# A change to a kernel

A Trainium2 kernel in Tile. Each change is traced through the code before it is run; then its result is given, and at the end why.

## The inputs

From the reference program:

~~~python
D_MODEL = 1024
BATCH = 1
SEQ = 512
DEPTH = 1
CHUNK = 64
QBLK = 128
ATT_HEADS = 16
ATT_HEAD_DIM = 64
ATT_WIDTH = ATT_HEADS * ATT_HEAD_DIM
POOL_WINDOWS = (2, 4, 8, 16)
POOL_GROUPS = len(POOL_WINDOWS)
POOL_WIDTH = D_MODEL
POOL_GROUP_DIM = POOL_WIDTH // POOL_GROUPS
SSM_EXPAND = 2
SSM_INNER = SSM_EXPAND * D_MODEL
SSM_HEAD_DIM = 64
SSM_HEADS = SSM_INNER // SSM_HEAD_DIM
SSM_GROUPS = 4
SSM_HEADS_PER_GROUP = SSM_HEADS // SSM_GROUPS
SSM_STATE = 128
SSM_CONV = 4
SSM_CONV_DIM = SSM_INNER + 2 * SSM_GROUPS * SSM_STATE
N_BRANCHES = 3
N_EXPERTS = 16
N_EXPERT_GROUPS = 4
EXPERTS_PER_GROUP = N_EXPERTS // N_EXPERT_GROUPS
TOP_K = 2
EXPERT_DFF = 512
MOE_BLOCK = 256
DEEPNORM_ALPHA = (2 * DEPTH) ** 0.25
DEEPNORM_BETA = (8 * DEPTH) ** -0.25
LN_EPS = 1e-5
RMS_EPS = 1e-6
IN_SPLITS = (ATT_WIDTH, ATT_WIDTH, ATT_WIDTH, ATT_HEADS, POOL_WIDTH,
             SSM_INNER, SSM_CONV_DIM, SSM_HEADS, N_BRANCHES * D_MODEL)
IN_WIDTH = sum(IN_SPLITS)
~~~

The reference program's inputs, by name, type and shape:

~~~text
x: float32 [1, 512, 1024]
c: float32 [1, 1024]
w_in: float32 [1, 1024, 12336]
b_forget: float32 [1, 16]
w_attn_o: float32 [1, 1024, 1024]
w_pool: float32 [1, 4, 256, 256]
pool_scale: float32 [1, 1024]
conv_w: float32 [1, 4, 3072]
conv_b: float32 [1, 3072]
dt_bias: float32 [1, 32]
a_log: float32 [1, 32]
d_skip: float32 [1, 32]
ssm_norm_w: float32 [1, 2048]
w_ssm_o: float32 [1, 2048, 1024]
w_out: float32 [1, 1024, 1024]
w_ada: float32 [1, 1024, 6144]
b_ada: float32 [1, 6144]
ln_mix_g: float32 [1, 1024]
ln_mix_b: float32 [1, 1024]
ln_ffn_g: float32 [1, 1024]
ln_ffn_b: float32 [1, 1024]
w_router: float32 [1024, 16]
b_router: float32 [16]
w_exp_gate: float32 [1, 16, 1024, 512]
w_exp_up: float32 [1, 16, 1024, 512]
w_exp_down: float32 [1, 16, 512, 1024]
~~~

## The kernel

This version passes the check below. Parts that the changes do not touch are left out, as marked.

~~~python
import math
from contextlib import nullcontext
import concourse.bass as bass
import concourse.tile as tile
from concourse import mybir
from concourse.bass import ds, IndirectOffsetOnAxis
F32 = mybir.dt.float32
F32R = mybir.dt.float32r
BF16 = mybir.dt.bfloat16
I32 = mybir.dt.int32
AF = mybir.ActivationFunctionType
OP = mybir.AluOpType
AX = mybir.AxisListType
PSUM = bass.MemoryType.PSUM
DRAM = bass.MemoryType.DRAM
P = 128
D = 1024
S = 512
NB = S // P
KD = D // P
H = 16
G = 4
E = 16
ST = 3
ALPHA = 2.0 ** 0.25
BIG = 1e30
C_ID, C_TRI, C_STR, C_BEF, C_MASK = 0, 128, 256, 384, 512
C_SEL, C_REC, C_KEY, C_G4, C_IE, C_IOB, C_PU, C_SGN, C_TA, C_TB, C_SLOT, C_N = 640, 656, 720, 736, 740, 756, 763, 769, 770, 774, 778, 906
# ... lines 29 to 34 stand in the diff
    def dump(self, name, ap, rows=None):
        if name in self.dbg:
            d = self.dbg[name]
            self.nc.sync.dma_start(d, ap)
    def pool(self, name, space=None, side="left"):
        if space is None:
            return self.tc.tile_pool(name=name, bufs=1, side=side, reuse_waits="tile")
        return self.tc.tile_pool(name=name, bufs=1, space=space)
    def ht_tiles(self):
        return [self.HT.tile([P, 4, S], F32R, name=f"ht{g}", tag=f"ht{g}", bufs=1) for g in range(4)]
    def hs(self, k):
        t = self.ht[k // 2]
        return t[:, k % 2], t[:, 2 + k % 2]
    def mm_tile(self, name="mm"):
        return self.psum.tile([P, 512], F32, name=name, tag="mm", bufs=4)
    def aux_tile(self, name="aux"):
        return self.psum.tile([P, 512], F32, name=name, tag="aux", bufs=4)
    def split(self, hi, lo, src, eng=None):
        self.nc.scalar.copy(hi, src)
        (eng or self.nc.vector).tensor_tensor(lo, src, hi.bitcast(F32), OP.subtract)
    def weights(self, src, n=2048, parts=2):
        w = self.W
        raw = w.tile([P, 2048], F32, name="raw", tag="raw", bufs=self.w_bufs[0])
        hi = w.tile([P, 2048], F32R, name="whi", tag="whi", bufs=self.w_bufs[1])
        lo = w.tile([P, 2048], F32R, name="wlo", tag="wlo", bufs=self.w_bufs[2])
        self.nc.sync.dma_start(raw[:, :n], src)
        st = n // parts
        for i in range(parts):
            s = slice(i * st, (i + 1) * st)
            self.split(hi[:, s], lo[:, s], raw[:, s])
        return hi, lo
    def mm3(self, ps, lh, ll, rh, rl, first, last):
        mm = self.nc.tensor.matmul
        mm(ps, lh, rh, start=first, stop=False)
        mm(ps, lh, rl, start=False, stop=False)
        self.last_mm = mm(ps, ll, rh, start=False, stop=last)
    def rsqrt(self, pool, var, n, eps, scale=1.0):
        t = pool.tile([P, n], F32, name="nr_v", tag="nr_v", bufs=2)
        y = pool.tile([P, n], F32, name="nr_y", tag="nr_y", bufs=2)
        self.nc.vector.tensor_scalar(t, var, scale, eps, op0=OP.mult, op1=OP.add)
        self.last_pow = self.nc.gpsimd.tensor_tensor(y, t, self.mhalf[:, :n], OP.pow)
        return y
    def ln_stats(self, pool, x):
        v = self.nc.vector
        st = pool.tile([P, 2, 6], F32, name="bst", tag="bst", bufs=2)
        for i in range(2):
            v.bn_stats(st[:, i], x[:, i * 512:(i + 1) * 512])
        mv = pool.tile([P, 2], F32, name="bmv", tag="bmv", bufs=2)
        v.bn_aggr(mv, st)
        return mv
    def proj_t(self, wt, j, ncol=256, nk=8, act=None, k0=0, ps=None, first=True, last=True):
        hi, lo = wt
        if ps is None:
            ps = self.mm_tile()
        for k in range(nk):
            c = slice(k * ncol + j * P, k * ncol + (j + 1) * P)
            a, l = self.hs(k) if act is None else (t[k0 + k] if isinstance(t, list) else t[:, k0 + k] for t in act)
            self.mm3(ps, hi[:, c], lo[:, c], a, l, first and k == 0, last and k == nk - 1)
        return ps
    def proj_n(self, wt, b):
        hi, lo = wt
        ps = self.mm_tile()
        for k in range(KD):
            c = slice(k * 256, (k + 1) * 256)
            t = slice(b * P, (b + 1) * P)
            h, l = self.hs(k)
            self.mm3(ps[:, :256], h[:, t], l[:, t], hi[:, c], lo[:, c], k == 0, k == KD - 1)
# ... lines 102 to 104 left out
    def build(self):
        with self.pool("const") as self.K, self.pool("psum", PSUM) as self.psum, \
                self.pool("dram", DRAM) as self.dr, self.pool("big") as self.big, self.pool("w") as self.W:
            self.w_bufs = (3, 2, 2)
            self.h_d = self.dr.tile([S, D], F32, name="h_d")
            self.y_d = self.dr.tile([2 * S, D], F32, name="y_d")
# ... lines 111 to 134 left out
            self.F.release()
# ... lines 136 to 160 left out
    def prologue(self):
# ... lines 162 to 165 left out
        for b in range(NB):
            x = T.tile([P, D], F32, name="x", tag="x", bufs=4)
            nc.sync.dma_start(x, self.I["x"][b * P:(b + 1) * P, :])
            xt.append(x)
        cond = self.cond = K.tile([P, KD], F32, name="cond")
        t = T.tile([P, KD], F32, name="ct")
        nc.scalar.activation(t, s[:, S_C:S_C + 8], AF.Tanh, scale=0.5)
# ... lines 173 to 175 left out
        st = T.tile([P, NB, 2, 6], F32, name="st")
        for b in range(NB):
            for i in range(2):
                nc.vector.bn_stats(st[:, b, i], xt[b][:, i * 512:(i + 1) * 512])
            nc.vector.bn_aggr(mv[:, b], st[:, b])
        rstd = self.rsqrt(T, mv[:, :, 1], NB, 1e-5)
        for b in range(NB):
            nc.vector.tensor_scalar(xt[b], xt[b], mv[:, b, 0:1], rstd[:, b:b + 1], op0=OP.subtract, op1=OP.mult)
        acc = T.tile([P, 2048], F32, name="acc")
        for k in range(KD):
            raw = self.W.tile([P, 2048], F32, name="raw", tag="raw", bufs=self.w_bufs[0])
            nc.sync.dma_start(raw, self.I["wada"][k])
            for h in range(2):
                q = slice(h * 1024, (h + 1) * 1024)
                if k == 0:
                    nc.vector.tensor_scalar(acc[:, q], raw[:, q], cond[:, 0:1], None, op0=OP.mult)
                else:
                    nc.vector.scalar_tensor_tensor(acc[:, q], raw[:, q], cond[:, k:k + 1], acc[:, q],
                                                   op0=OP.mult, op1=OP.add)
        ps = self.mm_tile()
# ... lines 196 to 202 left out
        self.split(self.fh, self.fl, self.wfd)
        for k in range(KD):
            ps = self.aux_tile()
# ... lines 206 to 209 left out
            self.split(*self.hs(k), hf)
    def decays(self):
# ... lines 212 to 214 left out
        ps = self.mm_tile()
        for k in range(KD):
            c = slice(k * 48, (k + 1) * 48)
            self.mm3(ps[:48], fh[:, c], fl[:, c], *self.hs(k), k == 0, k == KD - 1)
        zt = T.tile([48, S], F32, name="zt")
        v.tensor_scalar(zt, ps[:48], s[:48, S_B48:S_B48 + 1], self.c[:48, C_SGN:C_SGN + 1], op0=OP.add, op1=OP.mult)
        pz = self.aux_tile()
        for b in range(NB):
            nc.tensor.transpose(pz[:, b * 48:(b + 1) * 48], zt[:, b * P:(b + 1) * P], self.ident[:48, :48])
# ... lines 224 to 230 left out
        v.tensor_copy(z, pz[:, :n])
        v.scalar_tensor_tensor(a, z, -1.0, z, op0=OP.mult, op1=OP.max)
        nc.scalar.activation(a, a, AF.Exp, scale=-1.0)
# ... lines 234 to 254 left out
        ps = self.aux_tile()
        daf = da[:, :, :].rearrange("p b c -> p (b c)")
        for i, l in enumerate((self.tri, self.strict, self.ones)):
# ... lines 258 to 263 left out
        pf = self.aux_tile()
# ... lines 265 to 270 left out
        nc.scalar.activation(fr[0:16], pf[:16], AF.Copy, scale=-1.0)
        v.scalar_tensor_tensor(fr[32:48], pf[:16], -1.0, fr[0:16].bitcast(F32), op0=OP.mult, op1=OP.subtract)
    def conv(self, ps, cc, out):
# ... lines 274 to 276 left out
        nc.scalar.activation(acc, ps, AF.Identity, scale=w(3), bias=s[:, S_CB + cc:S_CB + cc + 1])
        for i in (1, 2, 3):
            nc.vector.scalar_tensor_tensor(acc[:, i:], ps[:, :S - i], w(3 - i), acc[:, i:], op0=OP.mult, op1=OP.add)
        nc.scalar.activation(out, acc, AF.Tanh, scale=0.5)
        nc.vector.scalar_tensor_tensor(out, out, 1.0, acc, op0=OP.add, op1=OP.mult)
    def ssd_proj(self, g):
        nc, T = self.nc, self.T
        xsn = T.tile([P, NB, 512], F32, name="xsn", tag="xsn", bufs=1)
        for u in range(2):
            wt = self.weights(self.I["wu"][5 * g + u])
            for j in range(2):
# ... lines 288 to 291 left out
                pt = self.aux_tile()
                for b in range(NB):
                    self.transpose(pt[:, b * P:(b + 1) * P], xst[:, b * P:(b + 1) * P])
                nc.scalar.activation(xsn[:, :, i * P:(i + 1) * P], pt[:, :].rearrange("p (b c) -> p b c", b=NB),
                                     AF.Copy, scale=0.5)
# ... lines 297 to 301 left out
        pt = self.aux_tile()
# ... lines 303 to 305 left out
        nc.scalar.activation(bmn, pt, AF.Copy, scale=0.5)
        zs = T.tile([P, NB, 512], F32, name="zs", tag="zs", bufs=1)
        for u in range(2):
            wt = self.weights(self.I["wu"][5 * g + 3 + u])
            for b in range(NB):
                ps = self.proj_n(wt, b)
                t = T.tile([P, 256], F32, name="zt", tag="ztan", bufs=2)
                nc.scalar.activation(t, ps[:, :256], AF.Tanh, scale=0.5)
                nc.vector.scalar_tensor_tensor(zs[:, b, u * 256:(u + 1) * 256], t, 1.0, ps[:, :256],
                                               op0=OP.add, op1=OP.mult)
        return xsn, bmt, cmt, bmn, zs
    def ssd_group(self, g, xsn, bmt, cmt, bmn, zs):
        nc, T, s = self.nc, self.T, self.s
        v = nc.vector
        hs = slice(g * 8, (g + 1) * 8)
# ... lines 321 to 323 left out
        yg = zs
        state = None
        for b in range(NB):
            tb = slice(b * P, (b + 1) * P)
            pc = self.aux_tile()
# ... lines 329 to 333 left out
            py = self.aux_tile()
            for q in range(2):
                h4 = slice(g * 8 + q * 4, g * 8 + q * 4 + 4)
                tb4 = self.tri[:, None, :].to_broadcast([P, 4, P])
                rs = []
                for nm, src in (("rh", self.dah.bitcast(F32)), ("rl", self.dal)):
                    r = T.tile([P, 4, P], F32R, name=nm, tag=nm, bufs=1)
                    nc.gpsimd.tensor_tensor(r, tb4, src[:, b, h4][:, :, None].to_broadcast([P, 4, P]), OP.mult)
                    rs.append(r)
                pe = self.aux_tile()
# ... lines 344 to 348 left out
                for r in range(4):
                    hc = slice((q * 4 + r) * 64, (q * 4 + r + 1) * 64)
# ... lines 351 to 354 left out
            if b:
                po = self.aux_tile()
# ... lines 357 to 360 left out
            if b < NB - 1:
                v.tensor_tensor(h8(xdt[:, :]), h8(xsn[:, b]), b8(self.dtd[:, b, hs]), OP.mult)
                pst = self.aux_tile()
                nc.tensor.matmul(pst, bmn[:, tb], xdt, start=True, stop=True)
                new = T.tile([P, 512], F32, name="st", tag="st", bufs=2)
# ... lines 366 to 371 left out
            v.tensor_tensor(yg[:, b], y, zs[:, b], OP.mult)
            nc.scalar.activation(y, yg[:, b], AF.Square, accum_out=ssq[:, b:b + 1])
        return yg, ssq
    def ssd_end(self, g, yg, ssq):
        nc, T, s = self.nc, self.T, self.s
        v = nc.vector
        rstd = self.rsqrt(T, ssq, NB, 1e-6, scale=0.25 / 512)
        v.tensor_scalar(rstd, rstd, 0.5, None, op0=OP.mult)
        for b in range(NB):
            v.tensor_scalar(yg[:, b], yg[:, b], rstd[:, b:b + 1], None, op0=OP.mult)
        yh = T.tile([P, 4, S], F32R, name="yh", tag="yh", bufs=1)
        yl = T.tile([P, 4, S], F32R, name="yl", tag="yl", bufs=1)
        for i in range(4):
            pt = self.aux_tile()
# ... lines 386 to 388 left out
            nc.scalar.activation(yh[:, i], pt, AF.Copy, scale=nw)
# ... lines 390 to 403 left out
    def gate(self, br, u, bufs=2, tag="gt", pool=None):
        wt = self.weights(self.I["wu"][36 + br * 4 + u])
        out = []
        for j in range(2):
            ps = self.proj_t(wt, j)
            t = (pool or self.T).tile([P, S], F32, name="gt", tag=tag, bufs=bufs)
            self.nc.scalar.activation(t, ps, AF.Tanh, scale=0.5)
            out.append(t)
# ... lines 412 to 430 left out
    def pool_branch(self):
# ... lines 432 to 434 left out
        raw = T.tile([P, 2048], F32, name="ra", tag="ra", bufs=4)
        nc.sync.dma_start(raw, self.I["wpool"])
        for i in range(2):
            h = slice(i * 1024, (i + 1) * 1024)
            self.split(wp[0][:, h], wp[1][:, h], raw[:, h])
        for g in range(4):
# ... lines 441 to 444 left out
            for j in range(2):
                ps = self.proj_t(wt, j)
                a = T.tile([P, 16 + S], F32, name="pa", tag="pa", bufs=3)
                u = T.tile([P, S], F32, name="pu", tag="pu", bufs=1)
# ... lines 449 to 452 left out
                while w < win:
                    n = T.tile([P, 16 + S], F32, name="pa", tag="pa", bufs=3)
                    lo = 2 * w - 1
                    v.tensor_tensor(n[:, lo:], a[:, lo:], a[:, lo - w:16 + S - w], OP.add)
# ... lines 457 to 461 left out
                self.split(ph[:, j], pl[:, j], a[:, 16:])
            self.ada_rest(g)
            gt = self.gate(1, g)
            for j in range(2):
                o = g * 2 + j
                ps = self.mm_tile()
                for k in range(2):
                    c = slice(g * 512 + k * 256 + j * P, g * 512 + k * 256 + (j + 1) * P)
                    self.mm3(ps, wp[0][:, c], wp[1][:, c], ph[:, k], pl[:, k], k == 0, k == 1)
                yp = T.tile([P, S], F32, name="yp", tag="yp", bufs=2)
                nc.scalar.activation(yp, ps, AF.Copy, scale=s[:, S_PS + o:S_PS + o + 1])
                v.scalar_tensor_tensor(yp, gt[j], 1.0, yp, op0=OP.add, op1=OP.mult)
                v.tensor_tensor(self.merged[:, o], self.merged[:, o], yp, OP.add)
        pt = self.aux_tile()
# ... lines 476 to 479 left out
    def att_branch(self):
        nc = self.nc
        v = nc.vector
        O = self.T
        al = []
        gts = []
        with self.pool("attw") as self.T:
            self.att_heads(al, O, gts)
        self.F = self.tc.alloc_tile_pool(name="wide", bufs=1, side="right", reuse_waits="tile")
        self.gm = self.mod_row(0, self.F, "yb", nc.gpsimd)
        self.gf = self.mod_row(3, self.F, "gf", nc.gpsimd)
# ... lines 491 to 493 left out
        with self.pool("attg") as self.T:
            ah = self.T.tile([P, KD, S], F32R, name="ah")
            for k in range(KD):
                nc.scalar.copy(ah[:, k], al[k])
                lo = O.tile([P, S], F32R, name="al", tag="al", bufs=KD + 1)
                v.tensor_tensor(lo, al[k], ah[:, k].bitcast(F32), OP.subtract)
                al[k] = lo
# ... lines 501 to 504 left out
            for u in range(4):
# ... lines 506 to 508 left out
                for j in range(2):
                    o = u * 2 + j
                    ps = self.proj_t(wt, j, act=(ah, al))
# ... lines 512 to 514 left out
                    for b in range(NB):
                        h, l = hb[b][:, o * P:(o + 1) * P], hb[b][:, D + o * P:D + (o + 1) * P]
                        mb = m[:, o, b * P:(b + 1) * P]
                        nc.scalar.activation(h, mb, AF.Copy, scale=0.5)
                        v.scalar_tensor_tensor(l, mb, 0.5, h.bitcast(F32), op0=OP.mult, op1=OP.subtract)
    def att_heads(self, out, O, gts):
        nc, T = self.nc, self.T
        v = nc.vector
        vn = T.tile([P, NB, D], F32, name="vn")
# ... lines 524 to 528 left out
        half = [slice(0, 64), slice(64, P)]
        k2s = []
        for hh in range(2):
            for i in range(2):
                t = T.tile([P, S], F32R, name=f"k2{hh}{i}")
                v.tensor_copy(t[half[1 - hh]], self.fr.bitcast(F32))
                k2s.append(t)
# ... lines 536 to 538 left out
        nc.scalar.dma_start(self.y_d[:, :].rearrange("(p r) (h d) -> p (r h) d", r=2 * S // P, d=S),
                            zero[:, None, :].to_broadcast([P, 2 * D // P, S]))
        pairs = [None] * KD
        for _ in self.att_pair(0, pairs):
# ... lines 543 to 545 left out
        live = {}
        for i in range(-ahead, len(items) + 1):
            j = i + ahead
            if j < len(items):
# ... lines 550 to 553 left out
                for _ in range(3):
# ... lines 555 to 561 left out
            if j % 8 == 7:
                for _ in fill:
                    pass
    def att_pair(self, c, pairs):
        nc, T = self.nc, self.T
        v = nc.vector
        half = [slice(0, 64), slice(64, P)]
        wt = self.weights(self.I["wu"][24 + c])
        pqk = []
        for j in range(2):
            ps = self.mm_tile()
            hi, lo = wt
            for k in range(KD):
                cs = slice(k * 256 + j * P, k * 256 + (j + 1) * P)
                self.mm3(ps, hi[:, cs], lo[:, cs], *self.hs(k), k == 0, k == KD - 1)
                yield
            pqk.append(ps)
        pq, pk = pqk
        ops = []
        for hh in range(2):
# ... lines 582 to 586 left out
            nc.scalar.activation(q1[a], pq[a], AF.Copy, scale=-0.125)
# ... lines 588 to 594 left out
            ops.append((q1, k1, q2, k2))
        pairs[c] = ops
    def att_gate(self, O, gts):
        hi, lo = self.weights(self.I["wu"][36])
        for j in range(2):
            ps = self.mm_tile()
            for k in range(KD):
                cs = slice(k * 256 + j * P, k * 256 + (j + 1) * P)
                self.mm3(ps, hi[:, cs], lo[:, cs], *self.hs(k), k == 0, k == KD - 1)
                yield
            t = O.tile([P, S], F32, name="gt", tag="gt", bufs=2)
            self.nc.scalar.activation(t, ps, AF.Tanh, scale=0.5)
            gts.append(t)
    def att_logits(self, item, pairs, prev):
# ... lines 609 to 613 left out
        if b == 0:
# ... lines 615 to 618 left out
            st = T.tile([P, 2 * NB], F32, name="mn", tag="mn", bufs=2)
            po = self.mm_tile()
        else:
            vv, st, po = prev["vv"], prev["st"], prev["po"]
# ... lines 623 to 628 left out
        mn, rs = st[:, b:b + 1], st[:, NB + b:NB + b + 1]
        ps = self.aux_tile()
# ... lines 631 to 635 left out
        nc.scalar.activation(l[:, :n], ps[:, :n], AF.Exp, scale=-1.0, bias=mn, accum_out=rs)
        v.reciprocal(rs, rs)
        v.tensor_scalar(l[:, :n], l[:, :n], rs, None, op0=OP.mult)
        return dict(item=item, vv=vv, st=st, po=po, ph=ph, pl=pl, l=l, n=n)
    def att_transpose(self, d):
        c, hh, b = d["item"]
        pt = self.aux_tile()
# ... lines 643 to 645 left out
        self.split(d["ph"][:, :b + 1, j], d["pl"][:, :b + 1, j], pt[:, :d["n"]].rearrange("p (k q) -> p k q", q=P))
    def att_values(self, d):
# ... lines 648 to 651 left out
        for kb in range(2 * g + 2):
            f = 1 if kb == 2 * g + 1 else 0
            q = slice((2 * g + f) * P, (2 * g + 2) * P)
# ... lines 655 to 660 left out
        if g:
            a, o = slice(hh * 64, hh * 64 + 64), slice(64 - hh * 64, 128 - hh * 64)
            tmp = self.T.tile([P, S], F32, name="l", tag="l", bufs=3)
            nc.scalar.copy(tmp[a], po[o])
            if hh == 0:
                self.att_out.append(self.att_O.tile([P, S], F32, name="al", tag="al", bufs=KD + 1))
            nc.vector.tensor_tensor(self.att_out[c][a], po[a], tmp[a], OP.add)
    def ada_rest(self, part):
# ... lines 669 to 671 left out
        if True:
            acc = self.T.tile([P, D], F32, name="acc2", tag="acc2", bufs=1)
            for kk in range(4):
                raw = self.T.tile([P, 2048], F32, name="ra", tag="ra", bufs=4)
                nc.sync.dma_start(raw, self.I["wada"][8 + part * 4 + kk])
                for i in range(2):
                    k = kk * 2 + i
                    if k == 0:
                        nc.vector.tensor_scalar(acc, raw[:, :D], self.cond[:, 0:1], None, op0=OP.mult)
                    else:
                        nc.vector.scalar_tensor_tensor(acc, raw[:, i * D:(i + 1) * D], self.cond[:, k:k + 1], acc,
                                                       op0=OP.mult, op1=OP.add)
            ps = self.aux_tile()
            for j in range(8):
                nc.tensor.matmul(ps[:, j:j + 1], acc[:, j * P:(j + 1) * P], self.ones[:, 0:1], start=True, stop=True)
            o = slice(part * 8, part * 8 + 8)
# ... lines 688 to 690 left out
    def mod_row(self, part, pool, name, eng=None):
        t = pool.tile([P, D], F32, name=name, tag=name)
        src = self.m_d[part * 8:(part + 1) * 8, :].rearrange("(o a) b -> o (a b)", o=1)
        self.md = (eng or self.nc.sync).dma_start(t, src.to_broadcast([P, D]))
        return t
    def row(self, i, F):
        t = F.tile([P, D], F32, name=f"row{i}")
        self.nc.sync.dma_start(t, self.I["rows"][i:i + 1, :].to_broadcast([P, D]))
        return t
    def out_weights(self, i):
        raw = self.fetch(self.I["wout"][i])
        g = self.gm[:, (i % 2) * 512:(i % 2) * 512 + 512][:, None, :].to_broadcast([P, 2, 512])
        for j in range(2):
            r = raw[:, j * 1024:(j + 1) * 1024].rearrange("p (k n) -> p k n", k=2)
            self.nc.gpsimd.tensor_tensor(r, r, g, OP.mult)
        self.seq2 = i < 2
        self.wo.append(self.halves(raw))
    def finish(self, X):
        nc, I = self.nc, self.I
        v = nc.vector
        self.X = X
# ... lines 712 to 719 left out
        pb = self.aux_tile()
# ... lines 721 to 727 left out
        x1 = self.x1 = self.big.tile([P, NB, D], F32, name="x1", tag="b16", bufs=1)
        lgp = self.aux_tile("lg")
# ... lines 730 to 740 left out
        for b in range(NB):
            nc.sync.dma_start(x1[:, b], I["x"][b * P:(b + 1) * P, :])
# ... lines 743 to 750 left out
        for b in range(NB):
            ps = [self.mm_tile() for _ in range(2)]
            for c, kk in ((0, 0), (1, 0), (0, 1), (1, 1)) if b == 0 else ((0, 0), (0, 1), (1, 0), (1, 1)):
                hi, lo = wt[kk * 2 + c]
                for j in range(4):
                    k = kk * 4 + j
                    kc = slice(j * 512, (j + 1) * 512)
                    hs, ls = slice(k * P, (k + 1) * P), slice(D + k * P, D + (k + 1) * P)
                    self.mm3(ps[c], self.hb[b][:, hs], self.hb[b][:, ls], hi[:, kc], lo[:, kc], k == 0, k == KD - 1)
            with self.tc.high_priority(offset=4000):
                h2, h = h, self.tok_block(X, b, ps, x1[:, b], lmg, lmb)
# ... lines 762 to 766 left out
        self.dump("x1", x1)
        with self.tc.high_priority(offset=4000):
            self.route(X, lgp[:, :NB * E].rearrange("p (b e) -> p b e", b=NB))
    def tok_block(self, X, b, ps, x1, lmg, lmb):
        v = self.nc.vector
        st = X.tile([P, 2, 6], F32, name="bst", tag="bst", bufs=2)
        mv = X.tile([P, 2], F32, name="bmv", tag="bmv", bufs=2)
        for c in range(2):
            cs = slice(c * 512, (c + 1) * 512)
            v.scalar_tensor_tensor(x1[:, cs], x1[:, cs], ALPHA, ps[c], op0=OP.mult, op1=OP.add)
            v.bn_stats(st[:, c], x1[:, cs])
        v.bn_aggr(mv, st)
        rstd = self.rsqrt(X, mv[:, 1:2], 1, 1e-5)
        self.mark0 = self.last_pow
        v.scalar_tensor_tensor(x1, x1, mv[:, 0:1], lmg, op0=OP.subtract, op1=OP.mult)
        v.scalar_tensor_tensor(x1, x1, rstd[:, 0:1], lmb, op0=OP.mult, op1=OP.add)
        mv = self.ln_stats(X, x1)
        rstd = self.rsqrt(X, mv[:, 1:2], 1, 1e-5)
        self.mark = self.last_pow
        h = X.tile([P, D], F32, name="h2", tag="h2", bufs=2)
        self.mark1 = v.tensor_scalar(h, x1, mv[:, 0:1], rstd[:, 0:1], op0=OP.subtract, op1=OP.mult)
        return h
    def tok_logits(self, X, b, h, scf, shf, wr, brow, pr):
        nc, v = self.nc, self.nc.vector
        ht = X.tile([P, KD, P], F32, name="h2t", tag="h2t", bufs=1)
        for q in range(2):
            pt = self.aux_tile()
# ... lines 794 to 798 left out
            else:
                nc.scalar.copy(o, pt)
        nc.tensor.matmul(pr, self.ones[0:1, :], brow, start=True, stop=False)
        for k in range(KD):
            nc.tensor.matmul(pr, ht[:, k], wr[:, k * E:(k + 1) * E], start=False, stop=k == KD - 1)
        eng = v if b == NB - 1 else nc.gpsimd
        for i in range(2):
            cs = slice(i * 512, (i + 1) * 512)
            with self.tc.issue_after(self.mark0.ins) if b == NB - 2 and i else nullcontext():
                eng.tensor_tensor(h[:, cs], h[:, cs], scf[:, cs], OP.mult)
                eng.tensor_tensor(h[:, cs], h[:, cs], shf[:, cs], OP.add)
        self.h_out.append(nc.scalar.dma_start(self.h_d[b * P:(b + 1) * P, :], h))
    def moe(self, X):
        nc, I = self.nc, self.I
        v = nc.vector
# ... lines 814 to 821 stand in the diff
            pj = X.tile([P, NB, 1], F32, name="pjd")
            v.tensor_copy(pj, self.pj[:, :, ds(i, 1)])
            rj = X.tile([P, NB, 4], BF16, name="rjd")
            v.tensor_copy(rj, self.R[:, :, ds(E + i, 1), :].rearrange("p b o c -> p b (o c)"))
            wi = X.tile([P, 6], I32, name="wid")
            v.tensor_copy(wi, self.widx[:, ds(i, 1), :].rearrange("p a u -> p (a u)"))
            ix = X.tile([P, 2], I32, name="ixd")
            ps = self.aux_tile()
            nc.tensor.matmul(ps[:, :2], self.ones_b[0:1, :], self.base[:, 0], start=True, stop=False)
            self.onehot(X, ps[:, 0:2], pj[:, :, 0], rj)
            v.tensor_copy(ix, ps[:, :2])
            xt = X.tile([P, D], F32, name="xt0")
            nc.gpsimd.memset(xt, 0.0)
            self.fetch_rows(xt, ix[:, 0:1])
            k = [0]
            def take():
                k[0] += 1
                return self.halves(self.fetch(None, wi[:, k[0] - 1:k[0]]))
# ... lines 840 to 847 stand in the diff
        for i in range(6, 12):
            self.raws.append(self.next_raw(i))
            if i in HB:
                self.after(self.load, self.h_out[HB[i]])
        self.used = self.flip = 0
        self.xt = [X.tile([P, D], F32, name=f"xt{i}") for i in range(2)]
        for t in self.xt:
            nc.gpsimd.memset(t, 0.0)
        self.ix = self.K.tile([P, E + 1, 2], I32, name="ix")
        with self.tc.high_priority(offset=4000):
            mark = self.slots(X, 0, 1)
            g0 = self.gather(0)
            self.slots(X, 1, 2)
            self.gather(1)
        with self.tc.issue_after(mark.ins):
            self.weigh()
            self.overflow()
        self.raws.append(self.next_raw(12))
        self.after(self.load, g0)
        self.perm = nc.values_load_multi_w_load_instructions(
            self.order[0:1, ST:], engines=[mybir.EngineType.SP], min_val=0, max_val=E - 1)[1]
        a = None
        x = self.stage_x(X, self.xt[0])
        for e in range(E - 1):
            self.slots(X, e + 2, e + 3)
            self.gather(e + 2)
            n = self.stage_a(X, x, self.take)
            x = self.stage_x(X, self.xt[(e + 1) % 2])
            if e:
                self.stage_d(X, a, self.ix[:, e - 1, 1:2], self.take)
            a = self.stage_t(X, *n)
            if e == 4:
                with self.tc.issue_after(self.silu.ins):
                    for b in range(NB):
                        nc.scalar.mul(x1[:, b], x1[:, b], ALPHA)
        keep = X.tile([P, 2048], F32R, name="raw3", tag="raw32", bufs=1)
        self.select(keep[:, D:])
        xs = [x, self.stage_x(X, self.xt[0], self.spare())]
        pg = [self.mm_tile() for _ in range(2)]
        for u in range(2):
            w = self.take()
            for c in range(2):
# ... lines 890 to 912 stand in the diff
        nc = self.nc
        self.sel = room[:, :].rearrange("p (c t) -> p c t", c=2)
        self.wy = self.K.tile([P, 2], F32, name="wy")
        pw = self.aux_tile()
        for c, pos in enumerate((self.pp[:, :, E - 1], self.pe)):
            g = self.K.tile([P, NB, P], F32, name="sel", tag="fr", bufs=1)
            pt = self.aux_tile()
            for b in range(NB):
                nc.vector.tensor_scalar(g[:, b], self.c[:, C_SLOT:C_SLOT + P], pos[:, b:b + 1], None, op0=OP.is_equal)
                self.transpose(pt[:, b * P:(b + 1) * P], g[:, b])
            for b in range(NB):
                nc.tensor.matmul(pw[:, c:c + 1], g[:, b], self.we1[:, b:b + 1], start=b == 0, stop=b == NB - 1)
            nc.scalar.copy(self.sel[:, c], pt)
        nc.vector.tensor_copy(self.wy, pw[:, :2])
    def next_raw(self, i):
# ... lines 928 to 932 left out
        raw = self.fetch(src)
        self.loads.append(self.load)
        if i >= 13:
            self.after(self.load, self.loads[-1 - OUT])
        return raw
    def take(self):
        i = self.used
        self.used += 1
        raw = self.raws[i] if i < len(self.raws) else self.next_raw(i)
        if i == 1:
            with self.tc.issue_after(self.mark.ins), self.tc.issue_after(self.mark1.ins):
                return self.halves(raw, pool=(0,))
        if i in (2, 3):
            with self.tc.issue_after(self.mark.ins):
                return self.halves(raw, pool=(0, 1))
        return self.halves(raw, pool=(1,) if i >= 4 and i % 6 == 5 else ())
    def onehot(self, X, ps, pos, R):
        nc = self.nc
        g = X.tile([P, NB, P], BF16, name="g1", tag="g1", bufs=1)
# ... lines 952 to 955 left out
    def slots(self, X, a, z):
        nc = self.nc
        ps = self.aux_tile()
# ... lines 959 to 976 left out
    def stage_x(self, X, xt, room=None):
        if room is None:
            xh, xl = (X.tile([P, KD, P], F32R, name=n, tag=n, bufs=1) for n in ("xh", "xl"))
        else:
            xh, xl = (room[:, i * D:(i + 1) * D].rearrange("p (k q) -> p k q", q=P) for i in range(2))
        for q in range(2):
            pt = self.aux_tile()
# ... lines 984 to 986 left out
            self.split(f(xh), f(xl), pt[:, :])
        return xh, xl
    def unit_a(self, ps, x, w, u):
        xh, xl = x
        hi, lo = w
        for k in range(4):
            kc = slice(k * 512, (k + 1) * 512)
            self.mm3(ps, xh[:, u * 4 + k], xl[:, u * 4 + k], hi[:, kc], lo[:, kc],
                     u == 0 and k == 0, u == 1 and k == 3)
    def stage_a(self, X, x, take):
        pg = []
        for m in range(2):
            ps = self.mm_tile()
            for u in range(2):
                self.unit_a(ps, x, take(), u)
            pg.append(ps)
        return pg
    def stage_t(self, X, g, u, room=None):
        nc = self.nc
        a = self.K.tile([P, 512], F32, name="a", tag="fr", bufs=1)
        self.silu = nc.scalar.activation(a, g, AF.Silu)
        nc.vector.tensor_tensor(a, a, u, OP.mult)
        pt = self.aux_tile()
        for k in range(4):
            self.transpose(pt[:, k * P:(k + 1) * P], a[:, k * P:(k + 1) * P])
        if room is None:
            ah, al = (X.tile([P, 4, P], F32R, name=n, tag=n, bufs=1) for n in ("ah2", "al2"))
        else:
            ah, al = (room[:, i * 512:(i + 1) * 512].rearrange("p (k q) -> p k q", q=P) for i in range(2))
        f = lambda t: t[:, :, :].rearrange("p a b -> p (a b)")
        self.split(f(ah), f(al), pt[:, :])
        return ah, al
    def stage_d(self, X, act, iy, take, last=False, out=None):
        nc = self.nc
        ah, al = act
        if self.loop:
            y = X.tile([P, D], F32, name="yb2", tag="yb2", bufs=1)
        else:
            self.flip ^= 1
            y = (X, self.F)[self.flip].tile([P, D], F32, name="yb", tag=("yb2", "yb")[self.flip], bufs=1)
        for c in range(2):
            hi, lo = take()
            ps = self.mm_tile()
            for k in range(4):
                kc = slice(k * 512, (k + 1) * 512)
                self.mm3(ps, ah[:, k], al[:, k], hi[:, kc], lo[:, kc], k == 0, k == 3)
            cs = slice(c * 512, (c + 1) * 512)
            if out is not None:
                nc.vector.scalar_tensor_tensor(y[:, cs], ps, iy, self.gf[:, cs], op0=OP.mult, op1=OP.mult)
                self.split(out[:, 0, cs], out[:, 1, cs], y[:, cs])
            elif last:
                nc.vector.tensor_tensor(y[:, cs], ps, self.gf[:, cs], OP.mult)
            else:
                nc.scalar.copy(y[:, cs], ps)
                nc.gpsimd.tensor_tensor(y[:, cs], y[:, cs], self.gf[:, cs], OP.mult)
        if out is not None:
            return
        with self.tc.issue_after(self.got.ins):
            nc.gpsimd.indirect_dma_start(out=self.y_d[:, :], out_offset=IndirectOffsetOnAxis(ap=iy, axis=0),
                                         in_=y[:, :], in_offset=None, bounds_check=2 * S - 1, oob_is_err=False)
    def begin(self, X):
        nc = self.nc
        self.ys, self.zs = [], []
        for b in range(NB):
            pool, tag, bufs = ((self.F2, "raw2", 2), (self.F2, "raw2", 2), (X, "raw4", 1), (self.W, "raw", self.w_bufs[0]))[b]
            y = pool.tile([P, 2, D], F32, name="yk", tag=tag, bufs=bufs)
# ... lines 1053 to 1098 stand in the diff
        else:
            i = "wwww"[self.seq] if self.seq < 4 else ("ffwww0123"[self.seq - 4] if self.seq < 13 else "ffzwww0123"[(self.seq - 13) % 10])
        self.seq += 1
        if i in "0123":
            return self.X.tile([P, 2048], dt, name="raw3", tag=f"raw3{i}", bufs=1)
        elif i == "z":
            return self.X.tile([P, 2048], dt, name="raw4", tag="raw4", bufs=1)
        elif i == "w":
            return self.W.tile([P, 2048], dt, name="raw", tag="raw", bufs=self.w_bufs[0])
        return self.F2.tile([P, 2048], dt, name="raw2", tag="raw2", bufs=2)
    def fetch(self, src, gather=None):
        raw = self.slot()
        if gather is None:
            self.load = self.nc.sync.dma_start(raw, src)
        else:
            self.nc.gpsimd.indirect_dma_start(out=raw[:, :], out_offset=None, in_=self.we_rows,
                                              in_offset=IndirectOffsetOnAxis(ap=gather, axis=0),
                                              bounds_check=E * 768 - 1, oob_is_err=False)
        return raw
    def halves(self, raw, pool=()):
        if self.seq2 % 2:
            hi = self.F.tile([P, 2048], F32R, name="whi2", tag="whi2", bufs=2)
            lo = self.F.tile([P, 2048], F32R, name="wlo2", tag="wlo2", bufs=2)
        else:
            hi = self.W.tile([P, 2048], F32R, name="whi", tag="whi", bufs=self.w_bufs[1])
            lo = self.W.tile([P, 2048], F32R, name="wlo", tag="wlo", bufs=self.w_bufs[2])
        self.seq2 += 1
        for i in range(2):
            sl = slice(i * 1024, (i + 1) * 1024)
            self.split(hi[:, sl], lo[:, sl], raw[:, sl], self.nc.gpsimd if i in pool else self.nc.vector)
        return hi, lo
    def route(self, X, lg):
# ... lines 1131 to 1138 left out
        NG = NB * 4
# ... lines 1140 to 1147 left out
        sel = T(NB, E)
        v.tensor_tensor(sel, pr, s[:, S_BR:S_BR + E][:, None, :].to_broadcast([P, NB, E]), OP.add)
        q = sel[:, :, :].rearrange("p b (g j) -> p (b g) j", g=4)
        first = lambda k: c[:, C_G4:C_G4 + 4][:, None, :].to_broadcast([P, k, 4])
        hi, lo, m1, m2, lm = T(NG, 2), T(NG, 2), T(NG, 1), T(NG, 1), T(NG, 1)
# ... lines 1153 to 1159 left out
        v.tensor_tensor(hi, q[:, :, 0:2], q[:, :, 2:4], OP.max)
        v.tensor_tensor(lo, q[:, :, 0:2], q[:, :, 2:4], OP.min)
        v.tensor_tensor(m1, hi[:, :, 0:1], hi[:, :, 1:2], OP.max)
        v.tensor_tensor(m2, hi[:, :, 0:1], hi[:, :, 1:2], OP.min)
        v.tensor_tensor(lm, lo[:, :, 0:1], lo[:, :, 1:2], OP.max)
        v.tensor_tensor(k0, q, bc(flat(m1), 4), OP.is_ge)
        v.tensor_tensor(m2, m2, lm, OP.max)
        v.tensor_tensor(w0, k0, first(NG), OP.mult)
# ... lines 1168 to 1173 left out
        v.tensor_tensor(ge, ge, first(NB), OP.mult)
        v.tensor_tensor(k1, w1, bc(flat(m2), 4), OP.is_ge)
        v.tensor_reduce(gy, ge, AX.X, OP.max)
        v.tensor_tensor(k1, k1, first(NG), OP.mult)
# ... lines 1178 to 1185 left out
        ps = self.aux_tile()
# ... lines 1187 to 1189 left out
        pt = self.aux_tile()
# ... lines 1191 to 1197 left out
    def weigh(self):
        v, K = self.nc.vector, self.K
        gw = self.gw = K.tile([P, 2 * NB], F32, name="gw")
        t = K.tile([P, NB, E], F32, name="wt")
        sm = K.tile([P, NB], F32, name="ws")
        for k in range(2):
            v.tensor_tensor(t, self.M[k], self.pr, OP.mult)
            v.tensor_reduce(gw[:, k * NB:(k + 1) * NB], t, AX.X, OP.add)
        v.tensor_tensor(sm, gw[:, :NB], gw[:, NB:], OP.add)
        v.reciprocal(sm, sm)
        for k in range(2):
            q = gw[:, k * NB:(k + 1) * NB]
            v.tensor_tensor(q, q, sm, OP.mult)
    def overflow(self):
# ... lines 1212 to 1236 left out
        for i, sft in enumerate((1, 2, 4, 8)):
# ... lines 1238 to 1264 left out
        last = slice(E - 1, E)
# ... lines 1266 to 1271 left out
        v.tensor_scalar(od[:, last], km, -1.0, float(E), op0=OP.mult, op1=OP.add)
# ... lines 1273 to 1278 left out
        for src, dst in ((self.p1, pp), (self.M[1], R[:, :, :E, 3])):
            v.tensor_tensor(d16, src[:, :, last].to_broadcast([P, NB, E]), src, OP.subtract)
# ... lines 1281 to 1284 left out
            if dst is pp:
                v.tensor_copy(pp[:, :, last], sum1)
            else:
                v.tensor_tensor(sum1, sum1, src[:, :, last], OP.subtract)
                v.tensor_tensor(dst[:, :, last], dst[:, :, last], sum1, OP.add)
        w1 = self.we1 = K.tile([P, NB], F32, name="we1")
        for k in range(2):
            v.tensor_tensor(d16, self.M[k], sb, OP.mult)
            v.tensor_reduce(sum1[:, :, 0], d16, AX.X, OP.add)
            gk = self.gw[:, k * NB:(k + 1) * NB]
# ... lines 1295 to 1307 left out
def _layout(inp):
# ... lines 1309 to 1320 left out
    for i, w in enumerate((2, 4, 8, 16)):
# ... lines 1322 to 1348 left out
    first = wa[:, :2048].reshape(KD, P, 2048)
    rest = wa[:, 2048:].reshape(4, 2, P, 4, D).transpose(3, 0, 2, 1, 4).reshape(16, P, 2048)
    A["wada"] = np.concatenate([first, rest], 0)
# ... lines 1352 to 1354 left out
    q0, k0, v0, f0, u0, z0, x0, d0, g0 = off[:9]
# ... lines 1356 to 1358 left out
    for i in range(G):
        us += [unit((x0 + i * 512 + j * 256, 256)) for j in range(2)]
        us.append(unit((x0 + 2048 + i * P, P), (x0 + 2560 + i * P, P)))
# ... lines 1362 to 1365 left out
    us += [unit((g0 + i * 256, 256)) for i in range(12)]
# ... lines 1367 to 1375 left out
    for m, nm in enumerate(("w_exp_gate", "w_exp_up")):
# ... lines 1377 to 1380 left out
def build(nc, arrays, dbg=None):
    I = {k: nc.dram_tensor(f"in_{k}_dram", a.shape, F32, kind="ExternalInput").ap() for k, a in arrays.items()}
    out = nc.dram_tensor("out_0_dram", (S, D), F32, kind="ExternalOutput").ap()
# ... lines 1384 to 1389 left out
def kernel(**inputs):
# ... lines 1391 to 1396 left out
    return r.results[0]["out_0_dram"].reshape(1, S, D)
~~~

## The check

Each version is built for the chip and then run in the instruction-level simulator with its race detector on. The run must end, and the outputs must be finite and agree with the reference within bounds. A version can fail by a data race, a semaphore race, a deadlock, NaN or inf, wrong values, a read of memory that it has not written, or a refusal by the build. The simulator fills memory that was never written with NaN and refuses most reads of bytes that still belong to an earlier tile. Tile gives a tile its slot at its first write; tiles of one tag take their slots in the order in which the code first writes them, while other ready work may be reordered; a deadlock over slots is found when the kernel is built. The race detector takes semaphore waits and drains, with what follows from them, as order. Queue order serves between TensorE's matmuls and transposes, except in the row-tile case below; on another engine it does not order a compute instruction's write after an earlier compute instruction's read, whatever the distance. It also counts as data races, when nothing orders them, two engines on one PSUM bank and 32-partition quadrant, reads included; two matmuls from different row tiles of one tiling mode into one bank and quadrant; and two Pool instructions in which different Q7 cores both read or both write the same 16 partitions, the cores being counted from each operand's start partition. A wait on an engine's compute instruction covers its earlier compute instructions. Most reads of SBUF or PSUM bytes last written under another tensor's name are refused, padding included.

## Change 1, to the kernel above

~~~diff
--- before.py
+++ after.py
@@ -29,6 +29,7 @@
 S_C, S_BADA, S_B48, S_ALOG, S_DSK, S_CW, S_CB, S_NW, S_PS, S_BR, S_N = 0, 8, 56, 57, 89, 121, 217, 241, 257, 265, 281
 OUT = 2
 HB = {6: 0, 7: 1, 10: 2}
+ALL = {getattr(mybir.EngineType, n) for n in ("SP", "PE", "DVE", "Activation", "Pool")}
 class Net:
     def __init__(self, tc, I, out, dbg=None):
         self.tc, self.nc, self.I, self.out, self.dbg = tc, tc.nc, I, out, dbg or {}
@@ -814,8 +815,9 @@
         self.X = X
         x1 = self.x1
         with self.tc.manual_schedule(engines={mybir.EngineType.SP}):
-            self.experts(X)
-        self.end(X)
+            t = self.experts(X)
+        with self.tc.manual_schedule(engines=ALL):
+            self.last(X, *t)
         n = nc.values_load(self.nob[0:1, 0:1], min_val=0, max_val=7)
         self.loop = True
         with self.tc.For_i(0, n, 1) as i:
@@ -840,8 +842,10 @@
             a = self.stage_t(X, *self.stage_a(X, self.stage_x(X, xt), take))
             self.stage_d(X, a, ix[:, 1:2], take, last=True)
             self.begin(X)
-            self.gated()
-            self.end(X)
+            self.gated(0, NB)
+            pz = self.sums()
+            self.spread(pz, 0, 0)
+            self.end(X, pz)
     def experts(self, X):
         nc, x1 = self.nc, self.x1
         self.raws.append(self.next_raw(5))
@@ -890,23 +894,54 @@
                 self.unit_a(pg[c], xs[c], w, u)
         self.stage_d(X, a, self.ix[:, E - 2, 1:2], self.take)
         w = [self.take() for _ in range(2)]
-        pu = [self.mm_tile() for _ in range(2)]
-        for c in range(2):
-            for u in range(2):
-                self.unit_a(pu[c], xs[c], w[u], u)
-        w = [self.take() for _ in range(2)]
+        wd = [self.take() for _ in range(2)]
         self.begin(X)
         raw = lambda n, dt: self.W.tile([P, 2048], dt, name=n, tag="raw", bufs=self.w_bufs[0])
         self.rows = raw("rows", F32)
         for i in range(2):
             nc.sync.dma_start(self.rows[:, i * D:(i + 1) * D], self.I["rows"][2 + i:3 + i, :].to_broadcast([P, D]))
-        a = [self.stage_t(X, pg[c], pu[c], keep if c else None) for c in range(2)]
+        return xs, pg, w, wd, keep
+    def last(self, X, xs, pg, w, wd, keep):
+        nc, v = self.nc, self.nc.vector
+        pu = [self.mm_tile() for _ in range(2)]
+        for u in range(2):
+            self.unit_a(pu[0], xs[0], w[u], u)
+        t = [None, None]
+        self.unit_a(pu[1], xs[1], w[0], 0)
+        t[0] = self.stage_t(X, pg[0], pu[0])
+        self.unit_a(pu[1], xs[1], w[1], 1)
         self.yx = [X.tile([P, 2, D], F32R, name="yx", tag="raw33", bufs=1),
-                   raw("yx", F32R)[:, :].rearrange("p (i d) -> p i d", i=2)]
-        for c in range(2):
-            self.stage_d(X, a[c], self.wy[:, c:c + 1], iter(w).__next__, last=True, out=self.yx[c])
-            if not c:
-                self.gated()
+                   self.W.tile([P, 2, D], F32R, name="yx", tag="raw", bufs=self.w_bufs[0])]
+        h = [slice(0, 512), slice(512, D)]
+        def down(c, i):
+            ps = self.mm_tile()
+            ah, al = t[c]
+            hi, lo = wd[i]
+            for k in range(4):
+                kc = slice(k * 512, (k + 1) * 512)
+                self.mm3(ps, ah[:, k], al[:, k], hi[:, kc], lo[:, kc], k == 0, k == 3)
+            return ps
+        def keep_y(c, i, ps):
+            y = y_[c]
+            v.scalar_tensor_tensor(y[:, h[i]], ps, self.wy[:, c:c + 1], self.gf[:, h[i]], op0=OP.mult, op1=OP.mult)
+            self.split(self.yx[c][:, 0, h[i]], self.yx[c][:, 1, h[i]], y[:, h[i]])
+        y_ = [X.tile([P, D], F32, name="yb2", tag="yb2", bufs=1), self.F.tile([P, D], F32, name="yb", tag="yb", bufs=1)]
+        ps = down(0, 0)
+        t[1] = self.stage_t(X, pg[1], pu[1], keep)
+        keep_y(0, 0, ps)
+        ps = down(0, 1)
+        self.gated(0, 1)
+        keep_y(0, 1, ps)
+        ps = down(1, 0)
+        keep_y(1, 0, ps)
+        self.gated(1, 2)
+        pz = self.sums()
+        self.spread(pz, 0, 0)
+        ps = down(1, 1)
+        self.gated(2, 3)
+        keep_y(1, 1, ps)
+        self.gated(3, 4)
+        self.end(X, pz)
     def spare(self):
         return self.slot(F32R)
     def select(self, room):
@@ -1053,46 +1088,81 @@
             nc.sync.dma_start(y, self.y_d[2 * b * P:2 * (b + 1) * P, :].rearrange("(p k) d -> p k d", k=2))
             self.ys.append(y)
             self.zs.append(X.tile([P, D], F32, name="z", tag=("xt0", "xt1", "xh", "xl")[b], bufs=1))
-    def gated(self):
-        v, gw = self.nc.vector, self.gw
-        for b in range(NB):
-            y, z = self.ys[b], self.zs[b]
-            v.scalar_tensor_tensor(z, y[:, 0], gw[:, b:b + 1], self.x1[:, b], op0=OP.mult, op1=OP.add)
-            v.scalar_tensor_tensor(z, y[:, 1], gw[:, NB + b:NB + b + 1], z, op0=OP.mult, op1=OP.add)
-    def end(self, X):
+    def gated(self, a, z):
+        nc, gw = self.nc, self.gw
+        for b in range(a, z):
+            y, o = self.ys[b], self.zs[b]
+            g0, g1 = gw[:, b:b + 1], gw[:, NB + b:NB + b + 1]
+            if b < 2:
+                for k, g in enumerate((g0, g1)):
+                    nc.scalar.mul(y[:, k], y[:, k], g)
+                    nc.gpsimd.tensor_tensor(o, y[:, k], o if k else self.x1[:, b], OP.add)
+            else:
+                nc.vector.scalar_tensor_tensor(o, y[:, 0], g0, self.x1[:, b], op0=OP.mult, op1=OP.add)
+                nc.vector.scalar_tensor_tensor(o, y[:, 1], g1, o, op0=OP.mult, op1=OP.add)
+    def sums(self):
+        return [[self.aux_tile()] for _ in range(NB)]
+    def spread(self, pz, c, i, blocks=range(NB)):
+        h = slice(i * 512, (i + 1) * 512)
+        for b in blocks:
+            for k in range(2):
+                self.nc.tensor.matmul(pz[b][i], self.sel[:, c, b * P:(b + 1) * P], self.yx[c][:, k, h],
+                                      start=c == 0 and k == 0, stop=c == 1 and k == 1)
+    def end(self, X, pz):
         nc, v = self.nc, self.nc.vector
         lfg, lfb = self.rows[:, :D], self.rows[:, D:]
         st = X.tile([P, 4 * NB], F32, name="est")
-        h0, h1 = slice(0, 512), slice(512, D)
-        pz = [[self.mm_tile(), self.aux_tile()] for _ in range(NB)]
-        for c in range(2):
-            for b in range(NB):
-                for i in range(2):
-                    for p, h in zip(pz[b], (h0, h1)):
-                        nc.tensor.matmul(p, self.sel[:, c, b * P:(b + 1) * P], self.yx[c][:, i, h],
-                                         start=c == 0 and i == 0, stop=c == 1 and i == 1)
+        h = [slice(0, 512), slice(512, D)]
+        m, s0, s1, q = ([st[:, 4 * b + i:4 * b + i + 1] for b in range(NB)] for i in range(4))
+        r = [None] * NB
+        def add(b, i):
+            v.scalar_tensor_tensor(self.zs[b][:, h[i]], pz[b][i], 1.0, self.zs[b][:, h[i]], op0=OP.mult, op1=OP.add,
+                                   accum_out=(s0, s1)[i][b])
+        def mean(b):
+            add(b, 1)
+            v.tensor_scalar(m[b], s0[b], s1[b], -1.0 / D, op0=OP.add, op1=OP.mult)
+            nc.scalar.activation(self.ys[b][:, 1], self.zs[b], AF.Square, bias=m[b], accum_out=q[b])
+        def root(b):
+            r[b] = self.rsqrt(X, q[b], 1, 1e-5, scale=1.0 / D)
+        def norm(b):
+            v.tensor_tensor(m[b], m[b], r[b], OP.mult)
+            nc.scalar.activation(self.ys[b][:, 0], self.zs[b], AF.Identity, scale=r[b][:, 0:1], bias=m[b])
+        def gain(b):
+            o = self.ys[b][:, 0]
+            v.tensor_tensor(o, o, lfg, OP.mult)
+            for i in range(2):
+                nc.gpsimd.tensor_tensor(o[:, h[i]], o[:, h[i]], lfb[:, h[i]], OP.add)
+            nc.sync.dma_start(self.out[b * P:(b + 1) * P, :], o)
+        def first(b):
+            v.scalar_tensor_tensor(self.ys[b][:, 0], self.zs[b], m[b], lfg, op0=OP.add, op1=OP.mult)
+        def second(b):
+            o = self.ys[b][:, 0]
+            for i in range(2):
+                v.scalar_tensor_tensor(o[:, h[i]], o[:, h[i]], r[b][:, 0:1], lfb[:, h[i]], op0=OP.mult, op1=OP.add)
+                nc.sync.dma_start(self.out[b * P:(b + 1) * P, h[i]], o[:, h[i]])
+        self.spread(pz, 1, 0)
+        for p in pz:
+            p.append(self.mm_tile())
+        self.spread(pz, 0, 1)
+        self.spread(pz, 1, 1)
         for b in range(NB):
-            z, y = self.zs[b], self.ys[b]
-            m, s0, s1, q = (st[:, 4 * b + i:4 * b + i + 1] for i in range(4))
-            with self.tc.high_priority(offset=40):
-                for p, h, s in zip(pz[b], (h0, h1), (s0, s1)):
-                    v.scalar_tensor_tensor(z[:, h], p, 1.0, z[:, h], op0=OP.mult, op1=OP.add, accum_out=s)
-                v.tensor_scalar(m, s0, s1, -1.0 / D, op0=OP.add, op1=OP.mult)
-                o = y[:, 0]
-                nc.scalar.activation(y[:, 1], z, AF.Square, bias=m, accum_out=q)
-                rstd = self.rsqrt(X, q, 1, 1e-5, scale=1.0 / D)
-            if b < NB - 1:
-                v.tensor_tensor(m, m, rstd, OP.mult)
-                nc.scalar.activation(o, z, AF.Identity, scale=rstd[:, 0:1], bias=m)
-                v.tensor_tensor(o, o, lfg, OP.mult)
-                for h in (h0, h1):
-                    (v if b == 2 else nc.gpsimd).tensor_tensor(o[:, h], o[:, h], lfb[:, h], OP.add)
-                nc.sync.dma_start(self.out[b * P:(b + 1) * P, :], o)
-            else:
-                v.scalar_tensor_tensor(o, z, m, lfg, op0=OP.add, op1=OP.mult)
-                for h in (h0, h1):
-                    v.scalar_tensor_tensor(o[:, h], o[:, h], rstd[:, 0:1], lfb[:, h], op0=OP.mult, op1=OP.add)
-                    nc.sync.dma_start(self.out[b * P:(b + 1) * P, h], o[:, h])
+            add(b, 0)
+        mean(0)
+        mean(1)
+        mean(2)
+        root(0)
+        norm(0)
+        root(1)
+        mean(3)
+        norm(1)
+        first(2)
+        gain(0)
+        root(2)
+        gain(1)
+        first(3)
+        root(3)
+        second(2)
+        second(3)
     def slot(self, dt=F32):
         if self.loop:
             i = "01"[self.seq % 2]
~~~

### Trace

1. Hunks in order.
 - `ALL` is a set of five engine types.
 - `moe` keeps `experts` under manual order for SP, then runs the new `last` under manual order for all five engines.
 - The loop tail becomes `gated(0, NB)`, `sums`, `spread(pz,0,0)`, `end(X, pz)`.
 - `experts` takes `w` and `wd` (4 takes), runs `begin`, loads `rows`, and returns; the `pu` matmuls now come after `begin`.
 - `last` interleaves up-projection, `stage_t`, down-projection, `keep_y`, `gated` and `spread`. It touches tags mm, aux, fr, ah2/al2, raw33, raw, yb2, yb.
 - `gated` uses ACT and Pool for blocks 0 and 1, and DVE for 2 and 3.
 - `sums` takes 4 aux banks. `end` takes 4 mm banks and reorders the normalisation, with nr_v/nr_y at 2 slots.

2. Weight slots. Does the early take of `wd` need a release that only `last` supplies? The takes before it are gate u0, u1, `stage_d` d0, d1, then w0, w1, wd0, wd1. `self.seq2 % 2` alternates F and W, with 2 bufs each. One pool therefore sees u0, d0, w0, wd0: w0 needs u0 freed by the `pg` matmuls, and wd0 needs d0 freed by `stage_d(E-2)`. Both are in `experts`, so there is no cycle.

3. Raw slots, since `pu` now follows `begin`. `xs[1]` lives in `self.spare()` and is still read in `last`. Taking `seq` as starting at 0 with four `wout` fetches (the initialisation is left out), takes before the spare are 15·4 + 14·2 = 88, so seq is 92 and `"ffzwww0123"[(92-13)%10]` is index 9, "3". The spare is raw33. The eight later takes get f, f, z, w, w, w, 0, 1. Then `ys[0]`, `ys[1]` follow the f slots, `ys[2]` follows z, and `ys[3]`, `rows`, `yx[1]` follow the three w slots, all freed by splits in `experts`. `yx[0]` (raw33) is first written in `keep_y(0,0)`, after both `unit_a(pu1, xs[1], ...)` calls. Even with another offset, an SP load waiting for `xs[1]` would wait on PE work that needs only earlier loads.

4. `keep`. Does `stage_t(1, ..., keep)` overwrite the selection matrix? `select` was given `keep[:, D:]`; `stage_t` uses `room[:, i*512:(i+1)*512]` for i = 0, 1, that is columns 0 to 1023. They are disjoint.

5. mm banks in code order. At `pu0`, `pg0` and `pg1` are live, and the two `stage_d` tiles have been copied out. `pu1` makes 4. `down(0,0)` is first written after `stage_t(0)` has read `pg0` and `pu0`, which leaves 2 free. `down(0,1)` comes after `stage_t(1)`. `down(1,0)` and `down(1,1)` add one each, and `keep_y` frees each one. In `end` the four mm tiles are first written by `spread(pz,0,1)`, after `keep_y(1,1)` in the code. The mm limit of 4 holds throughout.

6. aux banks. Two `pt` tiles in the two `stage_t` calls are each freed by their split. The four `pz` tiles are first written after both. No aux tile follows until they are read by `add(b,0)`. In the loop, `onehot`, `stage_x` and `stage_t` all precede `sums`. Four banks suffice.

7. Could the fixed order on every engine make a ring?
 - PE: pu0, half of pu1, transposes of `a0`, rest of pu1, `down(0,0)`, transposes of `a1`, `down(0,1)`, `down(1,0)`, spreads, `down(1,1)`, spreads.
 - The `a0` transposes wait on ACT `silu` and the DVE multiply, which need only pg0 and pu0.
 - `a1` reuses fr after the `a0` transposes, which are earlier in code.
 - ACT at `gated(0,1)` waits for the `ys[0]` load, which waits for the scatter of `stage_d(E-2)`, all in `experts`.
 - Each wait found points backward in the code, so following code order closes no ring.

8. x tags and y tiles. `zs[2]`, `zs[3]` reuse xh and xl, which hold `xs[0]`. Their first writes are in `gated(2,3)` and `gated(3,4)`, after all reads of `xs[0]` by pu0. `y_[0]` (yb2) and `y_[1]` (yb) follow the `stage_d` tiles, whose scatters are earlier. The slots come free in time.

9. Accumulation groups. `pz[b][0]`: start only at c=0, k=0; then k=1; then in `end` c=1, k=0 and k=1 with stop. Between them, `down(1,1)` writes another bank. The Trainium skill's PSUM page says a starting matmul clears written-bits only in its own 2 KiB bank and the quadrants written. Each `pz` tile is a bank of its own, `[P, 512]` fp32. The open sums survive.

10. Values in `gated` for b<2: k=0 gives o = y0·g0 + x1; k=1 gives o = y1·g1 + o. This equals the old expression. Pool operands are `y`, `o` and `x1`, all SBUF, all starting at partition 0, so the same core serves the same partitions, and Pool touches no PSUM.

11. `end` arithmetic. `add(b,0)` and `add(b,1)` leave s0 and s1; m = (s0+s1)·(−1/D); Square with bias m sums q. `first`: (z+m)·lfg; `second`: ·r + lfb. `norm` and `gain`: z·r + m·r, then lfg and lfb. The same formulas result, on other blocks.

12. The nr_y slots: does `root(2)` overwrite r[0] too early? `root(0)`, `norm(0)`, `root(1)`, `norm(1)`, `root(2)`: r[0] was last read in `norm(0)`. `root(3)` takes r[1]'s slot after `norm(1)`. `second(2)` and `second(3)` need the two live ones. No block for lack of a slot.

13. A write after a read on one engine: `first(2)` on DVE writes `ys[2][:,0]`, which `gated` read on DVE, now before `root(2)`. The second `gated` instruction reads `o` written by that reader, so a read-after-write wait covers the reader's completion, and `add` follows from it. For b<2, `norm` on ACT overwrites `ys[b][:,0]` read by Pool; the Pool result `o` is read by DVE `add`, and ACT waits on that chain.

14. Engine legality. `nc.scalar.mul` with a `[P,1]` scale is a per-partition operand the engine takes. `add` has one PSUM input and one SBUF input. `yx[1]` as `[P, 2, D]` F32R has the same 8 KiB as before. The exact treatment by `manual_schedule` of leftover `experts` work is not printed.

15. Weighing. No fault was found. The riskiest new access is the first write of `yx[0]` in raw33 while `xs[1]` had lived there; the line `self.unit_a(pu[1], xs[1], w[1], 1)` standing before `keep_y(0, 0, ps)` closes it. The next risk is a ring under the all-engine order, which the slot counts exclude if that order follows the code. The forecast is a pass.

Verdict before the run: it passes the check (chance of passing: 75 in 100).

### Result

The version passed the check.

## Why change 1 passed

A near version deadlocked:

~~~text
DeadlockException: Deadlock detected!
Tile mm_11727 (needed by I-11728, InstMatmult from kernel.py::69) is waiting for a slot of tag 'mm' (without tag= or offset=, a tile's tag is its name) of pool 'psum' (bufs=4); all of that tag's slots are held by mm_11711, mm_11713, mm_11715, mm_11717.
If the tiles on a line above must be live at the same time, raise bufs= for their tag or give some of them another tag.
  line 1463, in kernel: build(nc, arrays)
  line 1453, in build: with tile.TileContext(nc) as tc:
~~~

From that version to this one:

~~~diff
--- before.py
+++ after.py
@@ -1102,5 +1102,5 @@
                 nc.vector.scalar_tensor_tensor(o, y[:, 1], g1, o, op0=OP.mult, op1=OP.add)
     def sums(self):
-        return [[self.mm_tile(), self.aux_tile()] for _ in range(NB)]
+        return [[self.aux_tile()] for _ in range(NB)]
     def spread(self, pz, c, i, blocks=range(NB)):
         h = slice(i * 512, (i + 1) * 512)
@@ -1142,4 +1142,6 @@
                 nc.sync.dma_start(self.out[b * P:(b + 1) * P, h[i]], o[:, h[i]])
         self.spread(pz, 1, 0)
+        for p in pz:
+            p.append(self.mm_tile())
         self.spread(pz, 0, 1)
         self.spread(pz, 1, 1)
~~~

The tightest place is the PSUM tag `mm`, with `bufs=4`, while `last` fixes the order on every engine. `spread(pz, 0, 0)` runs before `down(1, 1)`, whose `ps = self.mm_tile()` needs a bank, and the sums hold their banks until `add(b, 0)` reads them in `end`.

In the near version `sums` built `[self.mm_tile(), self.aux_tile()]`, so `pz[b][0]` was an `mm` tile. The eight matmuls of `spread(pz, 0, 0)` then took all four slots. The message fits: the holders mm_11711, mm_11713, mm_11715 and mm_11717 step by two, likely with an aux tile between each pair. Eight numbers, 11719 to 11726, separate the last pair from mm_11727, so I-11728 is likely the first matmul of `down(1, 1)`. It waits for slots that only later work frees.

Here `return [[self.aux_tile()] for _ in range(NB)]` puts the early half in `aux`, where no other tile is needed any more. `p.append(self.mm_tile())` comes after `down(1, 1)`, and `keep_y(1, 1, ps)` has read its bank. The rule, from the message, is that a tile waits while all slots of its tag are held; that a slot is given at first write is a stated rule of Tile.

On a chip. No chip run of this version is shown, and a pass in the simulator leaves that open.

The trace in hindsight. Steps 5 and 6 decided it: the four late tiles are "first written by `spread(pz,0,1)`, after `keep_y(1,1)` in the code", and the early four sit in `aux` after both `pt` tiles. Recounted, at most four `mm` tiles are live at each point, and four `aux` banks suffice. The near version's run shows this was the tight count, though step 15 ranked the raw33 reuse first.



Step 3 assumed the starting `seq` and the four `wout` fetches, since the lines that would show them are left out; given that, 88 + 4 = 92 and index 9 recount correctly. Step 14 left `manual_schedule` open. The pass settles, for the build and the simulator, the all-engine ring of step 7 and the slot reuse of steps 8 and 12.

To carry over. When a fixed instruction order opens accumulations early, count the slots of their PSUM tag from first write to last read, and check that tiles needed in between still find a slot in that tag.
